# A change to a kernel

A Trainium2 kernel in raw Bass. Each change is traced through the code before it is run; then its result is given, and at the end why.

## The inputs

From the reference program:

~~~python
D_MODEL = 1024
BATCH = 1
SEQ = 512
DEPTH = 2
CHUNK = 64
N_MIXERS = 2
N_A_LAYERS = (DEPTH + 1) // 2
N_B_LAYERS = DEPTH // 2
SGU_CHUNK = 2 * CHUNK
SGU_HALF = D_MODEL
SGU_GROUPS = 16
SGU_GROUP_DIM = SGU_HALF // SGU_GROUPS
RWKV_HEAD_DIM = 64
RWKV_HEADS = D_MODEL // RWKV_HEAD_DIM
DECAY_LORA = 64
AAA_LORA = 64
GATE_LORA = 160
GN_EPS = 64e-5
N_SHIFT_MIX = 6
FFN_DIM = 2816
CONV_WIDTH = 3
RMS_EPS = 1e-6
GRID_W = 64
NORM_EPS = 1e-6
NA_HEADS = 8
NA_HEAD_DIM = 64
NA_WIDTH = NA_HEADS * NA_HEAD_DIM
NA_KH_MAX = 8
NA_KW = 16
SSD_D_INNER = D_MODEL
SSD_HEAD_DIM = 64
SSD_HEADS = SSD_D_INNER // SSD_HEAD_DIM
SSD_GROUPS = 4
SSD_STATE = 128
SSD_CONV = 4
SSD_CHUNK = 128
SSD_CONV_DIM = SSD_D_INNER + 2 * SSD_GROUPS * SSD_STATE
DT_MIN = 0.001
DT_MAX = 0.1
EVEN_SPLITS = [NA_WIDTH, 2 * NA_WIDTH, 3 * NA_WIDTH,
               3 * NA_WIDTH + SSD_D_INNER,
               3 * NA_WIDTH + SSD_D_INNER + SSD_CONV_DIM]
EVEN_MIX_WIDTH = NA_WIDTH + SSD_D_INNER
def setup_inputs(seed=0):
    out = dict(first_inputs(seed))
    for name, value in second_inputs(seed + 1).items():
        if name != "x":
            out[name + "_2"] = value
    return out
def setup_inputs(seed=0):
    import zlib
    import numpy as np
    out = dict(_drawn_inputs(seed))
    spreads = {}
    factors = {'sgu_g_v': 3.076,
     'rwkv_w1': 8.0,
     'rwkv_w2': 8.0,
     'rwkv_a1': 8.0,
     'rwkv_a2': 8.0,
     'rwkv_ln_b': 4.823,
     'na_q_norm_2': 8.0,
     'na_k_norm_2': 8.0,
     'na_rel_bias_2': 8.0,
     'ssd_conv_b_2': 5.096,
     'ssd_D_2': 7.26,
     'ssd_out_norm_2': 3.558,
     'odd_mix_norm_2': 8.0,
     'gqa_q_norm_2': 8.0,
     'gqa_k_norm_2': 8.0,
     'ffn_norm_2': 3.324}
    for name, (base, spread) in spreads.items():
        noise = np.random.default_rng([zlib.crc32(name.encode()), seed]).standard_normal(out[name].shape)
        drawn = base * np.exp(spread * noise) if base else spread * noise
        out[name] = __import__('jax').numpy.asarray(drawn.astype(out[name].dtype))
    for name, factor in factors.items():
        out[name] = (out[name] * factor).astype(out[name].dtype)
    return out
~~~

## The kernel

This version passes the check below. Parts that the changes do not touch are left out, as marked.

~~~python
from contextlib import ExitStack, contextmanager
import numpy as np
import concourse.bass as bass
from concourse import mybir
F32 = mybir.dt.float32
F32R = mybir.dt.float32r
ACT = mybir.ActivationFunctionType
ALU = mybir.AluOpType
AX = mybir.AxisListType.X
P = 128
T = 512
D = 1024
KD = D // P
CH = 128
NCH = T // CH
# ... lines 16 to 18 left out
BLOCK = 32
NH = 16
# ... lines 21 to 40 left out
def build(nc, dram, out):
    with ExitStack() as whole:
# ... lines 43 to 66 left out
        psum = whole.enter_context(nc.psum_tensor("psum", [P, 8, T], F32))
# ... lines 68 to 108 left out
        def con(name, width=P, off=0, rows_=P):
            a = CONST_AT[name] + off
            return const[0:rows_, a:a + width]
        def col(name, i=0, n=1, rows_=slice(0, P)):
            a = VECTOR_AT[name] + i
            if isinstance(i, int):
                return vec[rows_, a:a + n]
            return vec[rows_, bass.ds(a, n)]
# ... lines 117 to 132 left out
        class Stream:
            def __init__(self, name):
                self.name, self.w = name, dram[name]
                self.parts = PARTS[self.w.shape[2] // P]
                self.units = self.w.shape[0] * len(self.parts)
                self.first = first_unit[name]
                self.body = max(R, 2 * len(self.parts))
                self.groups = self.units // self.body
                self.unrolled = name in ("sgu_in", "even_in", "qkv")
                self.tiles = self.body // len(self.parts)
            def place(self, r):
                m, part = divmod(r, len(self.parts))
                k0, nk = self.parts[part]
                return m, k0, nk, part == len(self.parts) - 1
# ... lines 147 to 214 left out
        def products(pe, name, rhs, taken, ready=None, bank_free=None, after_first=None, after_unit=None, bank_of=None):
            st = Stream(name)
            def body(g):
                for r in range(st.body):
# ... lines 219 to 224 left out
                    elif k0 == 0:
                        if first and bank_free:
                            bank_free(m)
                        wait(pe, taken, g * st.tiles + (m + 1 - st.tiles))
# ... lines 229 to 246 left out
        def split_high(act, st, g, r):
            nk = st.place(r % st.body)[2]
            n = g * st.body + (st.first + r)
            turn = g * (16 * st.body // R) + 16 * ((st.first + r) // R + 1)
            act.wait_ge(slot_filled[r % R], turn)
            wait(act, unit_done, n + (1 - HIGHS))
            nc.scalar.activation(high_r[:, r % HIGHS, 0:nk * P], ring[:, r % R, 0:nk * P], ACT.Copy).then_inc(unit_high, 1)
        def split_low(dve, st, g, r, ops=nc.vector):
            nk = st.place(r % st.body)[2]
            dve.wait_ge(unit_high, g * st.body + (st.first + r + 1))
            ops.tensor_tensor(ring_low[:, r % R, 0:nk * P], ring[:, r % R, 0:nk * P],
                                    high_r[:, r % HIGHS, 0:nk * P].bitcast(F32), ALU.subtract).then_inc(unit_low, 1)
# ... lines 259 to 301 left out
        def add_high(act, name, taken, inputs=None, handed=None, squares=None):
            tiles = Stream(name).tiles
            def read(g, m, done):
                act.wait_ge(taken, g * tiles + (m + 1))
# ... lines 306 to 309 left out
        def add_low(dve, name, taken, inputs=None, handed=None):
            tiles = Stream(name).tiles
            def add(g, m, done):
                done()
                x = tile_of(resid, g * tiles + m)
                nc.vector.tensor_tensor(x, psum[:, m, :], x, ALU.add).then_inc(taken, 1)
# ... lines 316 to 318 left out
        def sum_squares(pool, taken, squared, squares_summed, tiles=KD):
            for i in range(tiles):
                x, square = resid[:, i, :], arena[:, SQUARES + i % 2, :] if i else square_sum[:, :]
                pool.wait_ge(taken, i + 1)
# ... lines 323 to 485 left out
        class ToEven(Handed):
            def __init__(self):
                super().__init__(XH, XL, lambda i: col("even_in_g", i))
            def squares(self, act, i, m, totalled, gain_squared, gain_used):
# ... lines 490 to 493 left out
                nc.scalar.activation(square_sum[:, :] if first else arena[:, ZS + m % 2, :], tile_of(resid, i), ACT.Square,
                                     scale=col("final_g", i)).then_inc(gain_squared, 1)
            def sums(self, pool, taken, squared, summed, gain_squared, gain_used):
                for i in range(KD):
                    x, square = resid[:, i, :], arena[:, SQUARES + i % 2, :] if i else shrink[:, :]
                    pool.wait_ge(taken, i + 1)
# ... lines 500 to 510 left out
        def feed_forward(layer, out_name, out_rhs, out_inputs, out_ready=None, out_bank_free=None):
# ... lines 512 to 524 left out
            with phase("gain_ready", "gain_squared", "gain_used", "out_taken", "out_squared", "out_summed", "totalled", "guarded", "rooted", "inverted", "scaled", "biased",
# ... lines 526 to 530 left out
                def _(sp):
                    for name in (out_name, up, down):
                        load_stream(sp, name)
                    if last:
                        for m in range(KD):
                            sp.wait_ge(taken, m + 1)
# ... lines 537 to 561 left out
                def _(act):
# ... lines 563 to 565 left out
                    def read_conv(g, r, done):
# ... lines 567 to 570 left out
                        if r % 2:
                            act.wait_ge(conv_done, g * R + r)
                            nc.scalar.activation(rows[:, r // 2, :], work[:, r - 1, :], ACT.Silu).then_inc(gated, 1)
                    def read_gate(g, r, done):
                        if r % 2 == 0:
                            act.wait_ge(scaled, g * R + (r + 1))
                            wait(act, multiplied, g * 2 + (r // 2 + 1 - 2))
                            nc.scalar.activation(rows[:, r // 2, :], zs(r), ACT.Silu).then_inc(gated, 1)
# ... lines 579 to 587 left out
                def _(dve):
# ... lines 589 to 606 left out
                    def multiply(g, pair, value):
                        dve.wait_ge(gated, g * 2 + (pair + 1))
# ... lines 609 to 629 left out
        def sgu():
            XI, XR, U, YH, VT, MT, WC, V, VG, SQUARED, TOTAL = 0, 8, 16, 24, 32, 44, 52, 56, 58, 62, 63
# ... lines 632 to 634 left out
            wcv = span(WC, 4).rearrange("p (g t) -> p g t", g=NH)
# ... lines 636 to 645 left out
            with phase(*(f"x_loaded{i}" for i in range(KD)), "vec_loaded", "const_loaded", "ws_loaded", "squared", "added", "totalled",
# ... lines 647 to 649 left out
                    (block, *x_loaded, vec_loaded, const_loaded, ws_loaded, squared, added, totalled,
                     rooted, inverted, scaled, taken, v_squared, v_summed, gained, v_turned, v_kept,
                     v_totalled, v_guarded, v_rooted, v_inverted, v_scaled, v_scaled_pool, masked, mixed, kept_act,
                     kept_dve, y_turned, y_made, y_high, y_low, y_low_pool):
                def next_split(eng, split, n):
                    if n < TILES:
                        split(eng, st, n // R, n % R)
                    else:
                        split(eng, Stream(after), 0, n - TILES)
# ... lines 659 to 675 left out
                def _(pe):
                    def turn_v(j):
# ... lines 678 to 680 left out
                        for c in range(NCH):
                            tr = nc.tensor.transpose(psum[:, 5 + j % 2, c * P:(c + 1) * P], arena[:, VG + j % 2, c * P:(c + 1) * P], con("ident"))
# ... lines 683 to 689 stand in the diff
                        if pair >= 4:
                            kept(pe, pair - 4)
                        for g in (2 * pair, 2 * pair + 1):
                            nc.tensor.matmul(psum[:, 4 + pair % 4, g % 2 * 256:g % 2 * 256 + 256].rearrange("p (c f) -> p c f", c=NCH), wcv[:, g, :],
                                             vtv[:, :, g * HD:(g + 1) * HD], start=True, stop=True).then_inc(mixed, 1)
                    def turn_y(j):
# ... lines 696 to 702 left out
                        tr.then_inc(y_turned, 1)
# ... lines 704 to 723 left out
                    products(pe, name, two_parts(XI, XR), scaled, handed.ready(pe), after_unit=beside)
                @block.gpsimd
# ... lines 726 to 733 stand in the diff
                        nc.gpsimd.tensor_tensor(arena[:, SQUARED if i else TOTAL, :], home(i), home(i), ALU.mult).then_inc(v_squared, 1)
                        if i:
# ... lines 736 to 746 left out
                def _(act):
                    def gelu(n):
# ... lines 749 to 751 left out
                        nc.scalar.activation(home(n), zs(n), ACT.Gelu, bias=col("sgu_b", n + KD if n < KD else n - KD)).then_inc(taken, 1)
                        if n < KD:
                            act.wait_ge(taken, n + 1)
                            if n >= 2:
                                act.wait_ge(v_turned, n - 1)
                            nc.scalar.activation(arena[:, VG + n % 2, :], home(n), ACT.Copy, scale=col("sgu_gv", n)).then_inc(gained, 1)
# ... lines 758 to 762 left out
                    def keep_mixed(pair):
                        for g in (2 * pair, 2 * pair + 1):
                            act.wait_ge(mixed, 2 * pair + 2)
                            nc.scalar.activation(mtv[:, :, g * HD:(g + 1) * HD],
                                                 psum[:, 4 + pair % 4, g % 2 * 256:g % 2 * 256 + 256].rearrange("p (c f) -> p c f", c=NCH),
                                                 ACT.Identity, bias=col("sgu_bs", g)).then_inc(kept_act, 1)
# ... lines 769 to 812 left out
                def _(dve):
                    def scale(n):
                        dve.wait_ge(unit_done, st.first + n + 1)
                        if n >= 2:
                            dve.wait_ge(taken, n - 1)
                        nc.vector.tensor_tensor(zs(n), psum[:, n % 4, :], inverse[:, 0, :], ALU.mult).then_inc(scaled, 1)
                    def keep_mixed(pair):
                        for g in (2 * pair, 2 * pair + 1):
                            dve.wait_ge(mixed, 2 * pair + 2)
                            nc.vector.tensor_scalar(mtv[:, :, g * HD:(g + 1) * HD],
                                                    psum[:, 4 + pair % 4, g % 2 * 256:g % 2 * 256 + 256].rearrange("p (c f) -> p c f", c=NCH),
                                                    col("sgu_bs", g), None, ALU.add).then_inc(kept_dve, 1)
                    def make(j):
                        dve.wait_ge(y_turned, j + 1)
                        dve.wait_ge(taken, KD + j + 1)
# ... lines 828 to 883 left out
        def rwkv():
            XN, XX, MX, RR, KK, VV, WW, AA = (8 * i for i in range(8))
            UNITS, BLOCKS = 4 * NCH, P // BLOCK
# ... lines 887 to 889 left out
            g2_rest, r_k_heads, bonus_rows = work[:, 2, 0:256], work[:, 2, 256:512], work[:, 3, :]
            g2 = flat(rows[:, 0:2, :])
            HALF = 2 * CH
            def whole_of(s):
                return span(s, 8)
            def tile(slot):
                return arena[:, slot, :]
# ... lines 897 to 928 left out
            def changes(u):
                return u % 8 < 6
# ... lines 931 to 943 left out
            def read_key(i):
                return tile(KK + i if i < 4 else AA + i - 4)
# ... lines 946 to 972 left out
            def substitute(pool, b, steps):
                for n, t in enumerate(range(BLOCK - 1, 0, -1)):
                    w = BLOCK - t
                    part = square_sum[:, 0:t * w].rearrange("p (s w) -> p s w", w=w)
                    pool.wait_ge(steps, 2 * n + 2)
                    nc.gpsimd.tensor_tensor(part, lower[b][:, 0:t, t:t + 1].to_broadcast([P, t, w]),
                                            inv[b][:, t:t + 1, t:BLOCK].to_broadcast([P, t, w]), ALU.mult).then_inc(steps, 1)
                    pool.wait_ge(steps, 2 * n + 3)
                    nc.gpsimd.tensor_tensor(inv[b][:, 0:t, t:BLOCK], inv[b][:, 0:t, t:BLOCK], part, ALU.add).then_inc(steps, 1)
# ... lines 982 to 988 left out
            with phase("lw1_loaded", "w2_loaded", "a2_loaded", "ones_row",
# ... lines 990 to 1013 left out
                def _(sp):
# ... lines 1015 to 1020 left out
                    sp.wait_ge(spread_out, 8 * BLOCKS)
# ... lines 1022 to 1024 left out
                def _(pe):
# ... lines 1026 to 1067 left out
                    def spread_and_sum(i):
# ... lines 1069 to 1072 left out
                        if i == 4:
                            pe.wait_ge(diagonal_kept, 4 * BLOCKS)
                        if i:
                            pe.wait_ge(powered, i)
# ... lines 1077 to 1084 left out
                    def pair_of_units(n):
                        if n % 4 == 0:
                            pe.wait_ge(hats_done, n + 4)
                        if n % 4 >= 2:
# ... lines 1089 to 1094 stand in the diff
                                mm = nc.tensor.matmul(psum[:, 4 + 2 * (n % 2) + e, k * P:(k + 1) * P], lhs, rhs, start=True, stop=True)
# ... lines 1096 to 1102 stand in the diff
                            pe.wait_ge(masked, 4 * (u - 1) + 2 * step + 2)
                        for w, kind in enumerate(((N, RB), (AK, RK))[step]):
# ... lines 1105 to 1110 left out
                    def with_r(n):
# ... lines 1112 to 1117 left out
                        elif n < 6:
                            spread_and_sum(n - 2)
                        else:
                            pair_of_units(2 * n - 12)
                            pair_of_units(2 * n - 11)
# ... lines 1123 to 1134 stand in the diff
                            half, kp = divmod(n, 4)
                            pe.wait_ge(unit_low, st.first + n + 1)
# ... lines 1137 to 1154 left out
                    products(pe, "rwkv_k", two_parts(RR, VV), k_taken,
# ... lines 1156 to 1159 left out
                    def values(u, j, n=1):
                        c, _, i0 = place(u)
# ... lines 1162 to 1167 stand in the diff
                            pe.wait_ge(carried_kept, u)
                        for j in range(4):
# ... lines 1170 to 1172 left out
                    def corrections_in(u):
                        c, cs, i0 = place(u)
                        pe.wait_ge(masked, 4 * u + 3)
# ... lines 1176 to 1179 left out
                        if c:
                            pe.wait_ge(s_kept, 2 * changes_before(u - 1))
# ... lines 1182 to 1205 left out
                    def turn_keys(u):
                        c, cs, i0 = place(u)
                        if not changes(u):
                            return
                        if u:
                            pe.wait_ge(s_kept, 2 * changes_before(u))
                        else:
                            pe.wait_ge(masked, 4)
                        for w, slot in enumerate((AA, KK)):
# ... lines 1215 to 1218 left out
                    def bonus_sums(h):
                        pe.wait_ge(paired, KD)
# ... lines 1221 to 1228 stand in the diff
                                                bonus_rows[:, h * HALF + b * P:h * HALF + (b + 1) * P], con("ident"))
                    def gate(n):
                        if n == 0:
                            pe.wait_ge(g2_loaded, 16)
                            pe.wait_ge(masked, 4 * UNITS)
                        if n >= 4:
                            pe.wait_ge(g2_kept, n - 3)
                        nc.tensor.matmul(psum[:, n % 4, :], g2[:, n * P:(n + 1) * P], hidden_g, start=True, stop=False)
                    def gate_rest(m):
                        pe.wait_ge(rest_spread, 3)
                        for n in range(m, m + 4):
                            q = slice(n % 4 * 32, n % 4 * 32 + 32)
                            nc.tensor.matmul(psum[:, n % 4, :], g2_rest[q, n // 4 * P:(n // 4 + 1) * P], rows[q, 3, :],
                                             start=False, stop=True).then_inc(g2_done, 1)
                    def turn_output(i):
                        if i == 0:
                            pe.wait_ge(applied, 1)
                        if i == 3:
                            pe.wait_ge(y_kept, UNITS)
                        if i == 4:
                            pe.wait_ge(applied, 4)
                            pe.wait_ge(last_applied, 1)
                        if i >= 4:
                            pe.wait_ge(gated, i - 3)
                        for c in range(NCH):
                            tr = nc.tensor.transpose(psum[:, 4 + i % 4, c * P:(c + 1) * P], yt[:, c, i * P:(i + 1) * P], con("ident"))
                        tr.then_inc(y_turned, 1)
                    def output(u):
                        c, cs, i0 = place(u)
                        pe.wait_ge(round_kept, 3 * u + 3)
# ... lines 1259 to 1266 stand in the diff
                            if c and j % 2 == 0:
                                nc.tensor.matmul(psum[:, 7, j * HD:(j + 2) * HD], arena[:, RR + i0 + j // 2, cs],
                                                 state[:, i0 + j // 2, :], start=True, stop=False)
                            o = psum[:, 7, j * HD:(j + 1) * HD]
                            nc.tensor.matmul(o, kept(u, RB)[:, j, :], corrected[u % 2][:, j * HD:(j + 1) * HD],
# ... lines 1272 to 1277 stand in the diff
                            return
# ... lines 1279 to 1286 left out
                    for u in range(UNITS):
                        more = u + 1 < UNITS
# ... lines 1289 to 1294 left out
                        if more:
                            score(u + 1, 0)
                        else:
                            gate(0)
                            gate(1)
                        round_of(u, 0)
                        if more:
                            score(u + 1, 1)
                        else:
                            gate(2)
                        round_of(u, 1)
# ... lines 1306 to 1321 stand in the diff
                        turn_output(i)
                @block.scalar
                def _(act):
# ... lines 1325 to 1329 left out
                    def k_part_high(i):
                        act.wait_ge(k_mixed, i + 1)
                        nc.scalar.activation(rounded(RR)[:, i, :], tile(VV + i), ACT.Copy).then_inc(k_high, 1)
# ... lines 1333 to 1339 left out
                    def after_k(g, m, done):
                        n = 4 * g + m
                        done()
                        nc.scalar.activation(tile(KK + n), psum[:, m, :], ACT.Copy).then_inc(k_taken, 1)
# ... lines 1344 to 1348 left out
                        nc.scalar.activation(inverse[:, n % 2, :], tile(KK + n), ACT.Square, scale=col("k_k", n)).then_inc(squared, 1)
# ... lines 1350 to 1356 left out
                    def after_r(g, m, done):
                        n = 4 * g + m
                        done()
                        nc.scalar.activation(tile(RR + n), psum[:, m, :], ACT.Copy).then_inc(r_taken, 1)
# ... lines 1361 to 1363 left out
                        if n < 2:
                            for j in range(4 * n, 4 * n + 4):
# ... lines 1366 to 1369 left out
                                nc.scalar.activation(tile(AA + j), psum[:, 6 + j % 2, :], ACT.Sigmoid, bias=col("a0", j)).then_inc(a_kept, 1)
# ... lines 1371 to 1375 left out
                    def raise_powers(i):
# ... lines 1377 to 1384 left out
                        nc.scalar.activation(shrink[:, :], psum[:, 6, :], ACT.Exp, scale=-EXP_HALF).then_inc(powered, 1)
                    def keep_diagonal(n):
                        act.wait_ge(pair_scored, n + 1)
                        for b in range(BLOCKS):
                            to = diagonal[n // 4][quarter(b), 8 * (n % 4):8 * (n % 4) + 8, :]
                            src = psum[quarter(b), 4 + 2 * (n % 2):6 + 2 * (n % 2), :].rearrange("p e (k t) -> p e k t", k=4)
                            nc.scalar.activation(to.rearrange("p (k e) t -> p e k t", e=2), src[:, :, :, quarter(b)],
                                                 ACT.Copy).then_inc(diagonal_kept, 1)
# ... lines 1393 to 1403 left out
                    def spread(u):
# ... lines 1405 to 1410 left out
                        for b in range(BLOCKS):
# ... lines 1412 to 1414 left out
                    def after_v(g, m, done):
# ... lines 1416 to 1425 stand in the diff
                    split_and_read(act, "rwkv_v", split_high, after_v, early=values_out)
# ... lines 1427 to 1431 left out
                    def keep_keys(u):
                        if not changes(u):
# ... lines 1434 to 1439 left out
                    def keep_y(u):
                        c, _, i0 = place(u)
                        act.wait_ge(y_done, u + 1)
                        at = c * NH + 2 * i0
                        for j in range(4):
                            nc.scalar.activation(yt[:, c, (2 * i0 + j) * HD:(2 * i0 + j + 1) * HD], psum[:, 7, j * HD:(j + 1) * HD],
                                                 ACT.Copy, accum_out=mean[:, at + j:at + j + 1]).then_inc(y_summed, 1)
                        if u in (8, 9):
                            nc.scalar.activation(bonus_rows[:, (u - 8) * HALF:(u - 7) * HALF], psum[:, 7, HALF:2 * HALF], ACT.Copy)
                        if u in (10, 11):
                            for b in range(2):
                                to = bonus[:, (2 * (u - 10) + b) * NH:(2 * (u - 10) + b + 1) * NH]
                                src = psum[:, 7, HALF + b * P:HALF + (b + 1) * P].rearrange("p (q n) -> p q n", q=4)[:, :, 0:4]
                                nc.scalar.activation(to.rearrange("p (a q e) -> p q a e", a=2, q=4),
                                                     src.rearrange("p q (a e) -> p q a e", a=2), ACT.Copy)
                        act.wait_ge(y_summed, 4 * u + 4)
                        nc.scalar.activation(mean[:, at:at + 4], mean[:, at:at + 4], ACT.Copy, scale=-1.0 / HD).then_inc(y_mean, 1)
                        act.wait_ge(y_mean, u + 1)
                        for j in range(4):
                            x = psum[:, 7, j * HD:(j + 1) * HD]
                            sq = nc.scalar.activation(x, x, ACT.Square, bias=mean[:, at + j:at + j + 1],
                                                      accum_out=var[:, at + j:at + j + 1])
                        sq.then_inc(y_kept, 1)
# ... lines 1463 to 1466 left out
                    def keep_gate(m):
                        act.wait_ge(g2_done, m + 1)
                        nc.scalar.activation(tile(KK + m), psum[:, m % 4, :], ACT.Copy).then_inc(g2_kept, 1)
                    def output_high(i):
                        act.wait_ge(gated, i + 1)
                        nc.scalar.activation(rounded(XN)[:, i, :], tile(RR + i), ACT.Copy).then_inc(o_high, 1)
                    keep_carried(0)
                    for u in range(UNITS):
                        if u + 1 < UNITS:
                            spread(u + 1)
                        if u:
                            keep_y(u - 1)
                        keep_keys(u)
                        if u + 1 < UNITS:
                            keep_carried(u + 1)
                        if u in (9, 11, 13, 15):
                            root((u - 9) // 2)
# ... lines 1484 to 1497 stand in the diff
                    for i in range(4, KD):
                        output_high(i)
                @block.vector
                def _(dve):
                    nc.vector.tensor_scalar(own_share, col("mu", 2 * KD, KD), -1.0, 1.0, ALU.mult, ALU.add).then_inc(share_ready, 1)
                    dve.wait_ge(inverted, 1)
                    def k_rest(i):
                        dve.wait_ge(k_high, i + 1)
                        nc.vector.tensor_tensor(rounded(VV)[:, i, :], tile(VV + i), rounded(RR)[:, i, :].bitcast(F32),
                                                ALU.subtract).then_inc(k_low, 1)
                    def k_mix(i):
                        dve.wait_ge(k_shared, i + 1)
                        x = tile(VV + i)
                        nc.vector.scalar_tensor_tensor(out=x[:, 1:T], in0=tile(XN + i)[:, 0:T - 1], scalar=col("mu", 2 * KD + i), in1=x[:, 1:T],
                                                       op0=ALU.mult, op1=ALU.add).then_inc(k_mixed, 1)
                    for i in range(KD):
                        nc.vector.scalar_tensor_tensor(out=tile(XN + i), in0=resid[:, i, :], scalar=col("mix_g", 8 + i), in1=inverse[:, 0, :],
# ... lines 1515 to 1533 left out
                    def hats(i):
# ... lines 1535 to 1537 left out
                        nc.vector.scalar_tensor_tensor(out=kk, in0=k, scalar=col("k_k", i), in1=psum[:, 4 + i % 2, :],
                                                       op0=ALU.mult, op1=ALU.mult).then_inc(hat_steps, 1)
                        dve.wait_ge(hat_steps, 6 * i + 1)
                        dve.wait_ge(powered, i + 1)
                        nc.vector.scalar_tensor_tensor(out=whole_w(i), in0=kk, scalar=-1.0, in1=shrink_before,
                                                       op0=ALU.mult, op1=ALU.mult).then_inc(hat_steps, 1)
                        dve.wait_ge(hat_steps, 6 * i + 2)
                        nc.vector.scalar_tensor_tensor(out=shrink_before, in0=a, scalar=-1.0, in1=k,
                                                       op0=ALU.add, op1=ALU.mult).then_inc(hat_steps, 1)
                        dve.wait_ge(hat_steps, 6 * i + 3)
                        nc.vector.scalar_tensor_tensor(out=k, in0=shrink_before, scalar=col("k_a", i), in1=k,
                                                       op0=ALU.mult, op1=ALU.add).then_inc(hat_steps, 1)
                        nc.vector.tensor_tensor(a, a, kk, ALU.mult).then_inc(hat_steps, 1)
                        nc.vector.tensor_tensor(r, r, shrink[:, :], ALU.mult).then_inc(hat_steps, 1)
                        dve.wait_ge(hat_steps, 6 * i + 5)
# ... lines 1553 to 1566 left out
                    def mask(u, n):
                        kind = (N, RB, AK, RK)[n]
                        if u >= 2 and kind in (RB, AK):
                            dve.wait_ge(y_done, u - 1)
                        if u and kind == N:
                            dve.wait_ge(carried_done, u)
                        dve.wait_ge(scored, 2 * u + n // 2 + 1)
                        bank = score_bank(u, n // 2)
                        by = con("block_low") if kind == N else con("lt") if kind == AK else con("le")
                        at = n % 2 * 2 * P
                        nc.vector.tensor_tensor(kept(u, kind).rearrange("p (i e) t -> p e i t", e=2),
                                                psum[:, bank:bank + 2, at:at + 2 * P].rearrange("p e (i t) -> p e i t", t=P),
                                                by.unsqueeze(1).unsqueeze(1).to_broadcast([P, 2, 2, P]),
                                                ALU.mult).then_inc(masked, 1)
                    def during_v(g, m, done):
                        n = 4 * g + m
                        if n == 0:
                            dve.wait_ge(r_taken, KD)
                            dve.wait_ge(diagonal_kept, 4 * BLOCKS)
# ... lines 1586 to 1596 stand in the diff
                    split_and_read(dve, "rwkv_r", split_low, during_r)
                    split_and_read(dve, "rwkv_v", split_low, during_v)
# ... lines 1599 to 1604 left out
                    def keep_round(u, n):
                        dve.wait_ge(round_done, 3 * u + n + 1)
                        if n == 0:
                            dve.wait_ge(first_kept, u + 1)
                        if n == 2 and u >= 2:
                            dve.wait_ge(y_done, u - 1)
                        to = (second, third, corrected[u % 2])[n]
                        at = 4 * HD * (n % 2)
                        nc.vector.tensor_tensor(to, psum[:, 5, at:at + 4 * HD], first, ALU.add).then_inc(round_kept, 1)
                    def keep_state(u):
                        if not changes(u):
# ... lines 1616 to 1618 left out
                        for e in range(2):
                            ps, f = slice(e * HD, (e + 1) * HD), slice(e * HD, (e + 1) * HD)
                            s0 = state[ps, i0:i0 + 2, f]
# ... lines 1622 to 1630 stand in the diff
                        dve.wait_ge(y_kept, kept_units)
                        x = by_heads(var, n)
                        nc.vector.tensor_scalar(x, x, 1.0 / HD, 64e-5, ALU.mult, ALU.add).then_inc(var_ready, 1)
                    def invert(n):
                        dve.wait_ge(y_rooted, n + 1)
                        x = by_heads(var, n)
# ... lines 1637 to 1642 stand in the diff
                                                ALU.subtract).then_inc(o_low_last, 1)
                    dve.wait_ge(unit_done, v_end)
# ... lines 1645 to 1647 left out
                    for u in range(UNITS):
                        more = u + 1 < UNITS
                        keep_z(u)
                        keep_first(u)
                        if u:
                            keep_state(u - 1)
# ... lines 1654 to 1674 stand in the diff
                                                     (ln_w_of(4), ALU.mult), (v_of(4), ALU.add))):
                        if n:
                            dve.wait_ge(normed_dve, n)
                        if n == 2:
                            dve.wait_ge(post_loaded, 16)
# ... lines 1680 to 1690 stand in the diff
                @block.gpsimd
                def _(pool):
                    nc.gpsimd.memset(rows[HD:HD + 1, 0, :], 1.0).then_inc(ones_row, 1)
                    pool.wait_ge(ones_row, 1)
                    for i in range(ON_POOL):
                        pool.wait_ge(k_high, i + 1)
                        nc.gpsimd.tensor_tensor(rounded(VV)[:, i, :], tile(VV + i), rounded(RR)[:, i, :].bitcast(F32),
# ... lines 1698 to 1703 left out
                    def part(high, low, mixed, high_done, low_done):
# ... lines 1705 to 1711 left out
                    part(MX, WW, r_mixed, r_high, r_low)
                    pool.wait_ge(unit_done, r_first)
                    part(VV, XN, v_mixed, v_high, v_low)
# ... lines 1715 to 1724 left out
                    for i in range(KD):
                        nc.gpsimd.tensor_tensor(read_key(i), tile(RR + i), tile(KK + i), ALU.mult).then_inc(paired, 1)
                    done = [0]
                    def whiten(n):
# ... lines 1729 to 1732 left out
                        for to, with_, op in ((y, spread_over(mean, n), ALU.add), (y, spread_over(var, n), ALU.mult),
# ... lines 1734 to 1736 left out
                            wait(pool, normed_pool, done[0])
                            nc.gpsimd.tensor_tensor(to, to, with_, op).then_inc(normed_pool, 1)
# ... lines 1739 to 1754 stand in the diff
                                                ALU.subtract).then_inc(o_low_first, 1)
            parts = two_parts(XN, RR)
            feed_forward(1, "rwkv_o", parts, None,
                         lambda pe: lambda k: pe.wait_ge(o_low_first, k + 1) if k < 4 else pe.wait_ge(o_low_last, k - 3),
                         lambda pe: lambda m: pe.wait_ge(g2_kept, 5 + m))
# ... lines 1760 to 1765 left out
        def even():
# ... lines 1767 to 1769 left out
            st = Stream(name)
# ... lines 1771 to 1788 left out
            HEADS, UNITS, GW = NH, 2 * NH, 4 * HD
            def dtx(u):
                return span(20, 4)[:, (u % 8) * 256:(u % 8 + 1) * 256].rearrange("p (c f) -> p c f", c=NCH)
            def masked(grp, back):
# ... lines 1793 to 1833 left out
            with phase("silu_done", "normed", "dt_turned", "dt_kept", "abs_done", "exp_done", "ln_done", "gains_done", "dt_ready",
# ... lines 1835 to 1884 left out
                def _(pe):
# ... lines 1886 to 2059 left out
                    def turn_y(j):
                        if j == 0:
                            pe.wait_ge(added, HEADS)
                        else:
                            pe.wait_ge(gated, j)
                        for c in range(NCH):
                            tr = nc.tensor.transpose(psum[:, 5, c * P:(c + 1) * P], xt[:, c, j * P:(j + 1) * P], con("ident"))
                        tr.then_inc(y_turned, 1)
# ... lines 2068 to 2071 left out
                    def spread_gated(i):
                        pe.wait_ge(gate_inverted, 2 if i >= 6 else 1)
                        if i == 0:
                            pe.wait_ge(scaled, TILES)
                            pe.wait_ge(gated, KD)
# ... lines 2077 to 2140 left out
                def _(act):
# ... lines 2142 to 2231 left out
                    def square_gated(j):
                        act.wait_ge(gated, j + 1)
# ... lines 2234 to 2236 left out
                    def beside(n):
                        if n == 1:
                            act.wait_ge(cleared_before, 1)
                        if n == 3:
# ... lines 2241 to 2244 left out
                            nc.scalar.activation(small[:, 0:32], col("A_log", 0, 32), ACT.Exp).then_inc(gains_done, 1)
# ... lines 2246 to 2306 left out
                def _(dve):
# ... lines 2308 to 2318 left out
                    def scale(g, m, done):
# ... lines 2320 to 2323 left out
                        if n == GATES:
                            dve.wait_ge(inside_done, UNITS)
# ... lines 2326 to 2341 left out
                    def mask(grp):
                        dve.wait_ge(bc_done, grp + 1)
                        for back in range(2):
                            nc.vector.tensor_tensor(by_chunk(masked(grp, back)), by_chunk(psum[:, 4, :]),
                                                    con("ge" if back else "le").unsqueeze(1).to_broadcast([P, NCH, P]),
                                                    ALU.mult).then_inc(bc_kept, 1)
                    def carry(grp, which):
                        for k in which:
                            new, old = state_after[k], state_after[k - 1]
# ... lines 2351 to 2362 left out
                            nc.vector.tensor_tensor(new, psum[:, 4 + k % 2, :], new, ALU.add).then_inc(state_kept, 1)
# ... lines 2364 to 2379 left out
                    def scan_unit(u):
# ... lines 2381 to 2383 left out
                        nc.vector.tensor_tensor(work[:, u % 4, :], work[:, u % 4, :], masked(u // 8, u % 2), ALU.mult).then_inc(weighted, 1)
# ... lines 2385 to 2443 left out
                    def gate(j):
                        dve.wait_ge(y_turned, j + 1)
                        dve.wait_ge(silu_done, 16 + j + 1)
                        nc.vector.tensor_tensor(arena[:, Z + j, :], psum[:, 5, :], arena[:, Z + j, :], ALU.mult).then_inc(gated, 1)
# ... lines 2448 to 2598 left out
        def gqa():
# ... lines 2600 to 2628 left out
            with phase("rope_loaded", "squared", "gathered", "head_rooted", "head_inverted", "head_spread", "head_scaled", "rotated",
# ... lines 2630 to 2647 left out
                def _(pe):
# ... lines 2649 to 2652 left out
                    def gather(s):
                        part, i, count = in_part(s)
# ... lines 2655 to 2661 left out
                    def spread(s):
                        part, i, _ = in_part(s)
                        pe.wait_ge(head_inverted, part + 1)
# ... lines 2665 to 2743 left out
                def _(act):
# ... lines 2745 to 2749 left out
                    def heads(part):
                        act.wait_ge(gathered, FIRST if part == 0 else VALUES)
                        nc.scalar.activation(rows[:, part, :], psum[:, 4, :], ACT.Ln, bias=con("eps", 1), scale=1.0 / HD).then_inc(head_rooted, 1)
                        act.wait_ge(head_rooted, part + 1)
                        nc.scalar.activation(rows[:, part, :], rows[:, part, :], ACT.Exp, scale=-0.5).then_inc(head_inverted, 1)
# ... lines 2755 to 2938 left out
def layouts(a):
# ... lines 2940 to 2991 left out
    vectors = dict(
# ... lines 2993 to 2995 left out
        ln_b=cols(a["rwkv_ln_b"]),
# ... lines 2997 to 3018 left out
~~~

## The check

Each version is built for the chip and then run in the instruction-level simulator with its race detector on. The run must end, and the outputs must be finite and agree with the reference within bounds. A version can fail by a data race, a semaphore race, a deadlock, NaN or inf, wrong values, a read of memory that it has not written, or a refusal by the build. The simulator fills memory that was never written with NaN and refuses most reads of bytes that still belong to an earlier tile.

## Change 1, to the kernel above

~~~diff
--- before.py
+++ after.py
@@ -683,7 +683,7 @@
                         tr.then_inc(v_turned, 1)
                     def mix(pair):
                         if pair == 0:
-                            pe.wait_ge(masked, 1)
+                            pe.wait_ge(masked, 4)
                             pe.wait_ge(v_kept, KD)
                             pe.wait_ge(v_scaled, 2)
                             pe.wait_ge(v_scaled_pool, 2)
@@ -726,8 +726,11 @@
                 def _(pool):
                     pool.wait_ge(ws_loaded, 16)
                     pool.wait_ge(const_loaded, 16)
-                    nc.gpsimd.tensor_tensor(wcv, wcv, con("le").unsqueeze(1).to_broadcast([P, NH, P]), ALU.mult).then_inc(masked, 1)
+                    pool.wait_ge(taken, 1)
                     for i in range(KD):
+                        if i < 4:
+                            part = wcv[:, 4 * i:4 * i + 4, :]
+                            nc.gpsimd.tensor_tensor(part, part, con("le").unsqueeze(1).to_broadcast([P, 4, P]), ALU.mult).then_inc(masked, 1)
                         pool.wait_ge(taken, i + 1)
                         if i >= 2:
                             pool.wait_ge(v_summed, i - 1)
@@ -1089,6 +1092,8 @@
                             pe.wait_ge(diagonal_kept, BLOCKS * (n - 1))
                         if n % 4 == 1:
                             pe.wait_ge(powered, n + 3)
+                        if n in (4, 5):
+                            pe.wait_ge(masked, 2 * (n - 3))
                         for k in range(4):
                             for e in range(2):
                                 lhs, rhs = score_operands(2 * n + k // 2, 2 * (k % 2) + e, N)
@@ -1096,7 +1101,7 @@
                         mm.then_inc(pair_scored, 1)
                     def score(u, step):
                         if u == 0:
-                            pe.wait_ge(diagonal_kept, 8 * BLOCKS)
+                            pe.wait_ge(diagonal_kept, 4 * BLOCKS)
                         elif u == 1:
                             pe.wait_ge(v_taken, 8)
                         else:
@@ -1123,12 +1128,12 @@
                     def with_v(n):
                         if n < 4:
                             spread_and_sum(n + 4)
-                        elif n < 6:
-                            pair_of_units(2 * n - 4)
-                            pair_of_units(2 * n - 3)
-                        elif n == 6:
+                        elif n == 4:
                             score(0, 0)
                             score(0, 1)
+                        elif n < 7:
+                            pair_of_units(2 * n - 6)
+                            pair_of_units(2 * n - 5)
                     def token_products(name, x):
                         st = Stream(name)
                         for n in range(st.units):
@@ -1162,6 +1167,8 @@
                         f = (2 * i0 + j) * HD
                         return vt[:, c, f:f + n * HD]
                     def carry(u):
+                        if u == 0:
+                            pe.wait_ge(diagonal_kept, 8 * BLOCKS)
                         pe.wait_ge(masked, 4 * u + 1 if u else 2)
                         pe.wait_ge(spread_out, BLOCKS * (u + 1))
                         if u:
@@ -1221,8 +1228,9 @@
                         pe.wait_ge(post_loaded, 16)
                         for i in range(KD):
                             q = i % 4
-                            nc.tensor.matmul(psum[q * 32:(q + 1) * 32, 7, HALF:2 * HALF], r_k_heads[:, i * 32:(i + 1) * 32],
-                                             read_key(i)[:, h * HALF:(h + 1) * HALF], start=(i < 4), stop=(i >= 4))
+                            mm = nc.tensor.matmul(psum[q * 32:(q + 1) * 32, 7, HALF:2 * HALF], r_k_heads[:, i * 32:(i + 1) * 32],
+                                                  read_key(i)[:, h * HALF:(h + 1) * HALF], start=(i < 4), stop=(i >= 4))
+                        return mm
                     def turn_bonus(h):
                         for b in range(2):
                             nc.tensor.transpose(psum[:, 7, HALF + b * P:HALF + (b + 1) * P],
@@ -1259,8 +1267,6 @@
                         pe.wait_ge(masked, 4 * u + 4)
                         if u:
                             pe.wait_ge(y_kept, u)
-                        if u in (8, 9):
-                            bonus_sums(u - 8)
                         if u in (10, 11):
                             turn_bonus(u - 10)
                         for j in range(4):
@@ -1272,6 +1278,8 @@
                                              start=(c == 0), stop=False)
                             mm = nc.tensor.matmul(o, kept(u, RK)[:, j, :], values(u, j), start=False,
                                                   stop=(c == 0 or j % 2 == 1))
+                        if u in (8, 9):
+                            mm = bonus_sums(u - 8)
                         mm.then_inc(y_done, 1)
                     def change(u):
                         if not changes(u):
@@ -1306,16 +1314,19 @@
                         if not more:
                             gate(3)
                         turn_keys(u)
-                        if more and not changes(u):
+                        if not more:
+                            gate_rest(0)
+                        elif not changes(u):
                             carry(u + 1)
                         round_of(u, 2)
                         if more and changes(u):
                             carry(u + 1)
                     output(UNITS - 1)
-                    gate_rest(0)
-                    for i in range(4):
+                    for i in range(3):
                         turn_output(i)
-                    for n in range(4, KD):
+                    gate(4)
+                    turn_output(3)
+                    for n in range(5, KD):
                         gate(n)
                     gate_rest(4)
                     for i in range(4, KD):
@@ -1416,10 +1427,10 @@
                         n = 4 * g + m
                         if n < 4:
                             raise_powers(n + 4)
-                        elif n < 6:
-                            keep_diagonal(2 * n - 4)
-                            keep_diagonal(2 * n - 3)
-                        elif n == 6:
+                        elif 5 <= n < 7:
+                            keep_diagonal(2 * n - 6)
+                            keep_diagonal(2 * n - 5)
+                        elif n == 7:
                             spread(0)
                     split_and_read(act, "rwkv_k", split_high, after_k)
                     split_and_read(act, "rwkv_r", split_high, after_r)
@@ -1484,14 +1495,14 @@
                         if u == 12:
                             for q in range(1, 4):
                                 nc.scalar.activation(rows[q * 32:(q + 1) * 32, 3, :], hidden_g_rest, ACT.Copy).then_inc(rest_spread, 1)
-                        if u == 14:
-                            split_high(act, Stream("rwkv_o"), 0, 0)
-                    keep_y(UNITS - 1)
+                        if u in (13, 14):
+                            split_high(act, Stream("rwkv_o"), 0, u - 13)
                     for m in range(4):
                         keep_gate(m)
+                    keep_y(UNITS - 1)
+                    output_high(0)
                     root(4)
-                    split_high(act, Stream("rwkv_o"), 0, 1)
-                    for i in range(4):
+                    for i in range(1, 4):
                         output_high(i)
                     for m in range(4, KD):
                         keep_gate(m)
@@ -1586,11 +1597,12 @@
                             turn_in(0).then_inc(turned_in, 1)
                         if n < 4:
                             hats(n + 4)
+                        if n == 4:
+                            for k in range(4):
+                                mask(0, k)
                         if n == 6:
                             dve.wait_ge(diagonal_kept, 8 * BLOCKS)
                             turn_in(1).then_inc(turned_in, 1)
-                            for k in range(4):
-                                mask(0, k)
                             dve.wait_ge(steps0, SUBSTITUTED)
                             turn_back(0).then_inc(turned_back, 1)
                     split_and_read(dve, "rwkv_k", split_low, during_k)
@@ -1622,9 +1634,9 @@
                             new = psum[ps, 6, 0:2 * P].rearrange("p (i f) -> p i f", i=2)[:, :, f]
                             sc = scl[ps, i0:i0 + 2, c:c + 1].to_broadcast([HD, 2, HD])
                             if c:
-                                nc.vector.tensor_tensor(s0, new, s0, ALU.add).then_inc(s_added, 1)
+                                nc.vector.tensor_tensor(new, new, s0, ALU.add).then_inc(s_added, 1)
                                 dve.wait_ge(s_added, 2 * additions_before(u) + e + 1)
-                                nc.vector.tensor_tensor(s0, s0, sc, ALU.mult).then_inc(s_kept, 1)
+                                nc.vector.tensor_tensor(s0, new, sc, ALU.mult).then_inc(s_kept, 1)
                             else:
                                 nc.vector.tensor_tensor(s0, new, sc, ALU.mult).then_inc(s_kept, 1)
                     def variance(n, kept_units):
@@ -1637,6 +1649,11 @@
                         nc.vector.reciprocal(x, x).then_inc(y_inverted, 1)
                         if n == 4:
                             dve.wait_ge(y_inverted, 5)
+                    def gate_output(i):
+                        dve.wait_ge(y_turned, i + 1)
+                        dve.wait_ge(g2_kept, i + 1)
+                        nc.vector.scalar_tensor_tensor(out=tile(RR + i), in0=psum[:, 4 + i % 4, :], scalar=col("ln_b", i), in1=tile(KK + i),
+                                                       op0=ALU.add, op1=ALU.mult).then_inc(gated, 1)
                     def output_low(i):
                         dve.wait_ge(o_high, i + 1)
                         nc.vector.tensor_tensor(rounded(RR)[:, i, :], tile(RR + i), rounded(XN)[:, i, :].bitcast(F32),
@@ -1654,21 +1671,26 @@
                         keep_round(u, 0)
                         if u == UNITS - 1:
                             invert(3)
+                            split_low(dve, Stream("rwkv_o"), 0, 0)
                         if more:
                             mask(u + 1, 0)
                             mask(u + 1, 1)
                         keep_round(u, 1)
+                        if u == UNITS - 1:
+                            split_low(dve, Stream("rwkv_o"), 0, 1)
                         if more:
                             mask(u + 1, 2)
                             mask(u + 1, 3)
+                        keep_round(u, 2)
                         if u == 5:
                             dve.wait_ge(steps1, SUBSTITUTED)
                             turn_back(1).then_inc(turned_back, 1)
-                        keep_round(u, 2)
                         if u in (8, 10, 12, 14):
                             variance((u - 8) // 2, u)
                         if u in (9, 11, 13):
                             invert((u - 9) // 2)
+                    for i in range(3):
+                        gate_output(i)
                     variance(4, UNITS)
                     invert(4)
                     for n, (with_, op) in enumerate(((spread_over(mean, 4), ALU.add), (spread_over(var, 4), ALU.mult),
@@ -1680,11 +1702,8 @@
                         if n == 3:
                             dve.wait_ge(last_bonus, 1)
                         nc.vector.tensor_tensor(y_of(4), y_of(4), with_, op).then_inc(last_applied if n == 3 else normed_dve, 1)
-                    for i in range(KD):
-                        dve.wait_ge(y_turned, i + 1)
-                        dve.wait_ge(g2_kept, i + 1)
-                        nc.vector.scalar_tensor_tensor(out=tile(RR + i), in0=psum[:, 4 + i % 4, :], scalar=col("ln_b", i), in1=tile(KK + i),
-                                                       op0=ALU.add, op1=ALU.mult).then_inc(gated, 1)
+                    for i in range(3, KD):
+                        gate_output(i)
                         if i > 4:
                             output_low(i - 1)
                     output_low(KD - 1)
@@ -1739,16 +1758,12 @@
                             done[0] += 1
                         pool.wait_ge(normed_pool, done[0])
                         nc.gpsimd.tensor_tensor(y, y, v, ALU.add).then_inc(applied, 1)
-                    def weights_low(r):
-                        split_low(pool, Stream("rwkv_o"), 0, r, nc.gpsimd)
                     whiten(0)
                     whiten(1)
                     whiten(2)
-                    weights_low(0)
                     whiten(3)
                     pool.wait_ge(y_done, UNITS)
                     nc.gpsimd.tensor_tensor(v_of(4), v_of(4), spread_over(bonus, 4), ALU.mult).then_inc(last_bonus, 1)
-                    weights_low(1)
                     for i in range(4):
                         pool.wait_ge(o_high, i + 1)
                         nc.gpsimd.tensor_tensor(rounded(RR)[:, i, :], tile(RR + i), rounded(XN)[:, i, :].bitcast(F32),
~~~

### Trace

1. The diff in order:
- sgu `mix(0)` waits `masked` 4, and Pool masks `wcv` in four parts inside the `taken` loop.
- `pair_of_units` 4 and 5 wait `masked` 2 and 4.
- `score(0, ·)` waits `diagonal_kept` 4*BLOCKS, not 8*BLOCKS.
- `with_v` runs `score(0, 0)` and `score(0, 1)` at n=4, and pairs 4..7 at n=5,6.
- `carry(0)` waits `diagonal_kept` 8*BLOCKS.
- `bonus_sums` follows the output matmuls in bank 7.
- `gate_rest(0)` is earlier, and `gate(4)` comes before `turn_output(3)`.
- ACT: the diagonals move to n=5,6, `spread(0)` to n=7, and `keep_gate` and the weight splits move earlier.
- DVE: `mask(0, k)` at n=4; `keep_state` adds into PSUM bank 6; the `gate_output` calls are split; `split_low` replaces Pool's.

2. sgu mask. Part i covers groups 4i..4i+3, 512 columns, one of slots 52..55. Trips i=0..3 give `masked` 4, which `mix(0)` needs. Pool already needed `taken` 1 in trip 0, and `mix(0)` needs V complete anyway. No cycle appears; every group is masked once before PE reads it.

3. `keep_state`. `new` is float32 PSUM, output and sole PSUM input, with `s0` in SBUF, which is legal for VectorE. The second operation waits `s_added` for its own e. Bank 6 is now read until `s_kept`; `turn_keys(u)` waits `s_kept` 2*changes_before(u). That wait precedes the next unit's key work on PE.

4. Bonus sums. At u=8 and 9 the o groups are complete before `start=(i < 4)` clears the bits of bank 7. The Trainium skill's PSUM page says that only bits are cleared and data stay, so finished o values survive. For i=4..7 the same quadrant accumulates onto i-4. `y_done` hangs on the last of these, so ACT reads after them. This closes.

5. The tail. `gate_rest(0)` waits `rest_spread` 3, issued by ACT at u=12. ACT's `keep_gate` 0..3 needs `g2_done` 4, which PE issues before `output(15)`. `gate(4)` waits `g2_kept` 1, so bank 0 is free. `turn_output(3)` waits `y_kept` 16, and ACT issues `keep_y(15)` before `output_high(0)`. DVE `gate_output(0..2)` needs `y_turned` 3 and `g2_kept` 3, neither of which needs `variance(4)`. ACT's `output_high(0)` needs `gated` 1, issued before `variance(4)`. No cycle is visible. The split at ACT u=13,14 feeds DVE's `split_low` at u=15, also in order.

6. The banks of the early scores. `pair_of_units(n)` writes banks 4+2*(n%2)+e: pair 4 uses banks 4,5 and pair 5 uses 6,7. The new waits `masked` 2 before pair 4 and 4 before pair 5 fit `score(0, 0)` in banks 4,5 and `score(0, 1)` in 6,7. `score(1, ·)` waits `v_taken` 8 because it goes to the banks of the V products, so unit 0 cannot be there. The definition of `score_bank` is left out, but these waits agree.

7. Who used banks 4..6 immediately before? `with_v(0..3)` calls `spread_and_sum(4..7)`. The spread for i is read by DVE in `hats(i)` as `in1=psum[:, 4 + i % 2, :]`: bank 4 for i=6, bank 5 for i=7. The sum for i is read by ACT in `raise_powers(i)` from `psum[:, 6, :]`, which signals `powered`.

8. Old order: after `with_v(3)` came `pair_of_units(4)`, which waits `hats_done` n+4 = 8, since n%4 is 0. Then `pair_of_units(5)` waits `powered` n+3 = 8. Scores came later at n=6, behind both waits.

9. New order: after `with_v(3)` the first writer of banks 4,5 is `score(0, 0)` at n=4. Its printed branch for u=0 has one wait: `diagonal_kept` 4*BLOCKS = 16. That value was already demanded at `spread_and_sum(4)`, where `if i == 4` waits the same 16. So the wait orders nothing after `spread_and_sum(4)`. `hats(7)` reading bank 5 and `raise_powers(7)` reading bank 6 come later than that.

10. Is the operand side at risk? Unit 0 belongs to the first group, whose pairs 0..3 need `hats_done` 4 already. Operands are ready; the bank reuse is the question.

11. Could another PE wait cover `hats(7)`? `spread_and_sum(7)` waits `powered` 7, which covers only `raise_powers(6)`. Any `hats_done` wait there can reach at most 7, because `hats(7)` consumes its own spread. Between it and `score(0, 0)` PE has a V unit that waits `unit_low` st.first+5. That is `split_low` of unit 4. The loop of `split_and_read` is left out; a split must precede its unit's read, and with high parts double-buffered by `wait(act, unit_done, n + (1 - HIGHS))` splits run ahead. If the split of unit 4 is issued before `during_v` n=3, then `hats(7)` is not behind that wait. The printed lines contain nothing that orders it.

12. `score(0, 1)` likewise writes banks 6,7 with no `powered` 8 wait. The chain via `mask(0, ·)` does not help: DVE masks after `hats(7)`, but the mask waits for the score, not the reverse. `pair_of_units(4)` still has `hats_done` 8, but now it stands after the scores.

13. Consequence. PE may write bank 5 while VectorE reads it for `hats(7)`, and bank 6 while ScalarE reads for `powered` 8. The PSUM page calls two engines on one bank and quadrant a collision, and asks for a semaphore guard per bank. Here the guard was moved behind the write.

14. Weighing. Steps 2 to 5 close on the printed lines. The move of `score(0, ·)` ahead of the `hats_done` 8 and `powered` 8 waits leaves unordered PE writes against DVE and ACT reads, unless the hidden split order covers it. The forecast is a data race on PSUM banks 4..6, met in the rwkv V phase. Deadlock or wrong values look less likely.

Verdict before the run: it fails with a data race (chance of passing: 32 in 100).

### Result

The version failed with a data race.

~~~text
PsumBankConflict: PSUM bank conflict (core 0): PE WRITE(psum) and the earlier DVE READ(psum) both use PSUM bank 4, partitions 0-31, and nothing orders them: the earlier instruction is DVE instruction #474 and engine PE is only synchronized with DVE instructions through #473.
Prior Instruction I-6437 : DVE TensorScalarPtr wait:S[spread_done_2]>=7 out=[dt.float32@inverse_set+512:[[1024, 128], [1, 512]]] in=[dt.float32@arena_set+19456:[[32768, 128], [1, 512]], dt.float32@vec_set+142:[[738, 128], [1, 1]], dt.float32@psum_set+2048:[[4096, 128], [1, 512]]] op0=AluOpType.mult reverse0=False op1=AluOpType.mult reverse1=False apply_transpose=False is_tensor_scalar_addr=False is_scalar_tensor_tensor=True is_tensor_tensor_scan=False negate_second_output=False  update:S[hat_steps_2]++1
Current Instruction I-4091 :  PE Matmult wait:S[diagonal_kept_2]>=16 out=[dt.float32@psum_set+2048:[[4096, 128], [1, 128]]] in=[dt.float32@arena_set+28672:[[32768, 64], [1, 128]], dt.float32@work_set:[[2048, 64], [1, 128]]] start_tensor_calc=True stop_tensor_calc=True tile_size=(64, 128) tile_position=(0, 0) 
~~~

## Trying a fix

Step 9 found it. The message's DVE read, waiting `spread_done` 7, is `hats(6)` on bank 4; the PE write, waiting `diagonal_kept` 16, is `score(0, 0)`. Banks 5 and 6 need the same cure. The first score must wait for `hats_done` 8 and `powered` 8.

~~~diff
--- before.py
+++ after.py
@@ -1103,4 +1103,6 @@
                         if u == 0:
                             pe.wait_ge(diagonal_kept, 4 * BLOCKS)
+                            pe.wait_ge(hats_done, KD)
+                            pe.wait_ge(powered, KD)
                         elif u == 1:
                             pe.wait_ge(v_taken, 8)
~~~

`hats_done` 8 orders the reads of banks 4 and 5 before the scores, and `powered` 8 orders ACT's read of bank 6. Before the change PE made both waits at the same place, inside `pair_of_units(4)` and `pair_of_units(5)`, so no new cycle should arise. The remaining risk is a second fault hidden behind the first, in the earlier masks or the reordered tail, where left-out lines decide the storage. Chance of passing: 77 in 100.

The patched version failed with a data race.

~~~text
RaceCondition: Single-core race (core 0)
READ(spare_50) without proper synchronization with prior op WRITE(high_r) which is Activation instruction #642, but this READ is only synchronized with Activation instructions through #631.
Prior Instruction I-6151 : ACT Activation wait:S[unit_done]>=124 out=[dt.float32r@high_r_set+1024:[[2048, 128], [1, 1024]]] in=[dt.float32@ring_set+1024:[[4096, 128], [1, 1024]], 0, 1, 0] func=ActivationFunctionType.Copy  update:S[unit_high]++1
Current Instruction I-5377 :  PE Matmult wait:S[s_kept_2]>=24 out=[dt.float32@psum_set+2560:[[4096, 128], [1, 128]]] in=[dt.float32@spare_50_set+1792:[[2048, 128], [1, 128]], dt.float32@arena_set+28032:[[32768, 128], [1, 128]]] start_tensor_calc=True stop_tensor_calc=False tile_size=(128, 128) tile_position=(0, 0) 
~~~

### A second try, on top of the first

The first fault is gone; another that it hid now shows. ACT's write, waiting `unit_done` 124 and filling columns 1024 to 2047 of `high_r`, is `split_high` of `rwkv_o` unit 1, moved to u=14. PE's read, waiting `s_kept` 24 (twelve state changes) into bank 5, is `corrections_in(15)`. Its operand `spare_50_set+1792` fits `state[:, 6, :]`, likely placed from column 1024 on those bytes. `output(15)` reads state too, so the split must follow `y_done` 16; the old place after `keep_y(UNITS - 1)` gave that. DVE's `split_low` of unit 1 must then leave u=15: before `keep_round(15, 2)` it would wait for a split behind `output(15)`, which itself needs that round, a deadlock. Unit 0 writes the other half and stays at u=13.

~~~diff
--- before.py
+++ after.py
@@ -1498,9 +1498,10 @@
                             for q in range(1, 4):
                                 nc.scalar.activation(rows[q * 32:(q + 1) * 32, 3, :], hidden_g_rest, ACT.Copy).then_inc(rest_spread, 1)
-                        if u in (13, 14):
-                            split_high(act, Stream("rwkv_o"), 0, u - 13)
+                        if u == 13:
+                            split_high(act, Stream("rwkv_o"), 0, 0)
                     for m in range(4):
                         keep_gate(m)
                     keep_y(UNITS - 1)
+                    split_high(act, Stream("rwkv_o"), 0, 1)
                     output_high(0)
                     root(4)
@@ -1679,6 +1680,4 @@
                             mask(u + 1, 1)
                         keep_round(u, 1)
-                        if u == UNITS - 1:
-                            split_low(dve, Stream("rwkv_o"), 0, 1)
                         if more:
                             mask(u + 1, 2)
@@ -1694,4 +1693,5 @@
                     for i in range(3):
                         gate_output(i)
+                    split_low(dve, Stream("rwkv_o"), 0, 1)
                     variance(4, UNITS)
                     invert(4)
~~~

`keep_y(15)` waits `y_done` 16, so the second split follows every PE read of the state. DVE takes its low part after `gate_output(2)`; ACT reaches that split without needing anything DVE issues later, so no cycle arises, and `unit_high` and `unit_low` keep their order. The risk lies in storage shared by unit 0's early split and in the earlier writes of `output_high(0)` and `gate_output`, which left-out lines decide. Chance of passing: 74 in 100.

The patched version passed the check.

The pass confirms both cures together: the first scores wait for the bank readers, and the second weight split follows the last output. The waits add some order: `hats_done` 8 covers all of `hats(7)`, which itself waits `powered` 8. The change gives up its early split of unit 1. That `state` is the shared tensor rests on left-out lines. The first try's single hunk ran without the second try's, and the patched version was not run on a chip.

## Why change 1 failed

The deciding rule for the first fault is in the Trainium skill's PSUM page and the check's message: guard by bank and quadrant. Before the change, the waits for 8 in `pair_of_units` stood ahead of the scores in PE's order. On a chip an overlap raises `PSUM_COLLISION` with bad reads, and an early matmul also overwrites sums not yet read.

The second fault has another rule. Where two tensors lie on the same SBUF bytes, a write through one must be ordered after every earlier use of those bytes through the other, whichever engine makes it. The old place of the second weight split, after `keep_y(UNITS - 1)`, gave that order through `y_done`. At u=14 its wait on `unit_done` speaks only of earlier weight units, so PE could read weights in place of its own operand.

The trace in hindsight. The forecast was right for the first fault. Steps 8 and 9 decided it: the waits for 8 stood in `pair_of_units`, and the moved scores kept only a wait for 16.

Step 13 named `hats(7)` on bank 5, while the reported pair is `hats(6)` on bank 4, the other reader listed in step 7. Step 11 left the split order open; the message shows that no left-out wait reached even `hats(6)`. Step 6 inferred the left-out `score_bank`; the offset 2048 settles bank 4.

The bank 6 hazard of step 12 was not reported on its own; the patched version orders it with `powered` 8.

Step 5 called the split "also in order", and step 14 said that steps 2 to 5 close. The order that step 5 names, from ACT's split to DVE's `split_low`, holds; the second run refutes the closing in step 14 for unit 1, through storage that left-out lines decide. Step 5 followed the weights from ACT to DVE and did not ask what else lives on the bytes of `high_r`. Unit 0 stays at u=13 in the patched version, which passes.

To carry over. When a PE block moves ahead of another that writes the same PSUM banks, list the waits inside the block it overtakes and check that the moved block is still ordered after the last use, by any other engine, of each bank and quadrant that it writes. When a write to SBUF moves earlier, do the same for every tensor that shares its bytes.
